# A change to a kernel

A Trainium2 kernel in raw Bass. Each change is traced through the code before it is run; then its result is given, and at the end why.

## The inputs

From the reference program:

~~~python
D_MODEL = 1024
BATCH = 1
SEQ = 512
DEPTH = 2
N_MIXERS = 2
RMS_EPS = 1e-6
LN_EPS = 1e-5
CHUNK = 128
A_WIDTH = 2 * D_MODEL
A_GROUPS = 8
A_GROUP_DIM = A_WIDTH // A_GROUPS
B_WIDTH = 3 * D_MODEL // 2
B_HEADS = 12
B_HEAD_DIM = B_WIDTH // B_HEADS
CONV_WIDTH = 4
RG_C = 8.0
N_A_LAYERS = (DEPTH + 1) // 2
N_B_LAYERS = DEPTH // 2
DEPTH_2 = 1
N_MEM = 256
EPS = 1e-6
FOX_HEADS = 8
FOX_HEAD_DIM = 64
FOX_WIDTH = FOX_HEADS * FOX_HEAD_DIM
Q_BLOCK = 128
GDN_HEADS = 4
GDN_HEAD_DIM = 128
GDN_WIDTH = GDN_HEADS * GDN_HEAD_DIM
CHUNK_2 = 64
MIX_WIDTH = FOX_WIDTH + GDN_WIDTH
IN_PROJ_SIZES = (FOX_WIDTH, FOX_WIDTH, FOX_WIDTH, FOX_HEADS,
                 GDN_WIDTH, GDN_WIDTH, GDN_WIDTH, GDN_WIDTH, GDN_HEADS, GDN_HEADS)
IN_PROJ_WIDTH = sum(IN_PROJ_SIZES)
SPLIT_POINTS = tuple(np.cumsum(IN_PROJ_SIZES)[:-1].tolist())
MEM_HEADS = 4
MEM_HEAD_DIM = D_MODEL // MEM_HEADS
D_FF = 2816
FFN_RESIDUAL_WEIGHT = 0.5
_drawn_inputs = setup_inputs
def setup_inputs(seed=0):
    out = dict(first_inputs(seed))
    for name, value in second_inputs(seed + 1).items():
        if name != "x":
            out[name + "_2"] = value
    return out
def setup_inputs(seed=0):
    import zlib
    import numpy as np
    out = dict(_drawn_inputs(seed))
    spreads = {}
    factors = {'a_ln_w': 3.056,
     'a_ln_b': 7.842,
     'b_gate_a_b': 8.0,
     'b_gate_x_b': 8.0,
     'ffn1_pre_norm_2': 3.209,
     'ffn1_post_norm_2': 4.552,
     'gdn_out_norm_2': 5.106,
     'mix_post_norm_2': 4.205,
     'mem_pre_norm_2': 4.91,
     'mem_kv_norm_2': 3.409,
     'mem_post_norm_2': 17.773,
     'ffn2_pre_norm_2': 87.209,
     'ffn2_post_norm_2': 158.943}
    for name, (base, spread) in spreads.items():
        noise = np.random.default_rng([zlib.crc32(name.encode()), seed]).standard_normal(out[name].shape)
        drawn = base * np.exp(spread * noise) if base else spread * noise
        out[name] = __import__('jax').numpy.asarray(drawn.astype(out[name].dtype))
    for name, factor in factors.items():
        out[name] = (out[name] * factor).astype(out[name].dtype)
    return out
~~~

## The kernel

This version passes the check below. Parts that the changes do not touch are left out, as marked.

~~~python
from contextlib import ExitStack
import numpy as np
import concourse.bass as bass
from concourse import mybir
F32 = mybir.dt.float32
F32R = mybir.dt.float32r
I32 = mybir.dt.int32
ALU = mybir.AluOpType
ACT = mybir.ActivationFunctionType
AX = mybir.AxisListType
P = 128
SEQ = 512
TOK = SEQ // P
D = 1024
KD = D // P
# ... lines 16 to 35 left out
VEC_SIZES = (
# ... lines 37 to 39 left out
    ("gconv", 4 * 3 * GH), ("out_norm", 1), ("mem_pre", KD), ("mem_kv", KD), ("mem_post", KD),
    ("ffn2_pre", KD), ("ffn2_post", KD), ("small_bias", 1), ("a_log", 1),
# ... lines 42 to 55 left out
PHASES = [
# ... lines 57 to 61 left out
    Phase("ffn2_up", 22, 16), Phase("ffn2_down", 8, 22),
# ... lines 63 to 66 left out
    for ph in phases:
        ph.base = base
        base += ph.rounds
        assert ph.rounds % 2 == 0
def rounds(eng, ph, body, step=None, last_apart=False):
    before = step.n if step else 0
    for parity in range(2):
        body(parity, parity, 0)
    if ph.rounds > 2:
        per_pair = step.n - before if step else 0
        if ph.rounds // 2 - last_apart > 1:
            with eng.Fori(1, ph.rounds // 2 - last_apart) as pair:
                if per_pair:
                    step.at = pair * per_pair + before
                for parity in range(2):
                    body(pair * 2 + parity, parity, pair)
        if step:
            assert step.n == before + 2 * per_pair, "a pair's steps differ from the peeled pair's"
            step.at = step.n = before + per_pair * (ph.rounds // 2)
        if last_apart:
            for parity in range(2):
                body(ph.rounds - 2 + parity, parity, ph.rounds // 2 - 1)
def wait_alone(eng, sem, value, passed):
    eng.wait_ge(sem, value)
    if not isinstance(value, int):
        eng.sem_inc(passed, 1)
def _members(kind, *parts):
    return [(f"{name}_{kind}", n) for name, n in parts]
STATS = ("s0", 1), ("s1", 1), ("s2", 1), ("s2b", 1), ("m", 1), ("f1", 1), ("s3", 1), ("mx", 1), ("s4", 1), ("mo", 1), ("s5", 1), ("f2", 1)
SPLITS = ("s0", KD), ("s1", KD), ("s2", KD), ("m", KD), ("s3", KD), ("m2", KD), ("s4", KD), ("s5", KD)
SQUARES = ("s0", KD), ("s1", KD), ("s2", 2 * KD), ("m", KD), ("s3", KD), ("s4", KD), ("s5", KD)
# ... lines 98 to 107 stand in the diff
    *([(f"b_{b}", n * KB), (f"g_{g}", n * 3 * GH)] for b, g, n in (("xb", "xb", 1), ("xc0", "c0", 1), ("taps", "taps", 2), ("xc", "conv", 1))),
    *(_members(kind, ("fx", FOXH * TOK), ("ma", MH * TOK)) for kind in ("s", "nm", "e", "p", "t", "pt")),
    [("causal", 2), ("masks", 26)], [("b_thg", KB), ("g_th", 4 * GH)], [("b_sg", KB), ("fx_r", FOXH * TOK)],
    [("raw_first0", 16), ("mem_in", 32)], [("raw_first1", 16), ("stored", 16 * KD)],
    [("fx_o", FOXH), ("ma_o", 2 * MH)], [("fx_hi", FOXH // 2), ("ma_hi", 2 * MH)], [("fx_lo", FOXH // 2), ("ma_lo", 2 * MH)],
]
class Sems:
    def __init__(self, nc, ctx):
        self.nc, self.ctx, self.made, self.key, self.start = nc, ctx, {}, {}, {}
        for members in SHARED:
            total = 0
            for name, n in members:
                self.key[name], self.start[name] = members[0][0], total
                total += n
    def __call__(self, name):
        key = self.key.get(name, name)
        if key not in self.made:
            self.made[key] = self.ctx.enter_context(self.nc.semaphore(key))
        return self.made[key]
    def due(self, name, value):
        return self(name), value + self.start.get(name, 0)
class Chain:
    def __init__(self, eng, sem):
        self.eng, self.sem, self.at, self.n = eng, sem, 0, 0
    def __call__(self, instruction):
        instruction.then_inc(self.sem, 1)
        self.at = self.at + 1
        self.n += 1
        self.eng.wait_ge(self.sem, self.at)
def first(r):
    return isinstance(r, int) and r == 0
def build(nc, dram, out, phases=PHASES, dump=None):
# ... lines 140 to 142 left out
    with ctx:
# ... lines 144 to 149 left out
        F = place("branch_out", 32, [KD, SEQ])
        YAT = 48
# ... lines 152 to 155 left out
        RB = place("rms_rows", 202, [SEQ])
# ... lines 157 to 164 left out
        PS = [ctx.enter_context(nc.psum_tensor(f"bank{i}", [P, SEQ], F32))[:, :] for i in range(8)]
        S = Sems(nc, ctx)
# ... lines 167 to 186 left out
        Y_H = place("ffn_y_hi", YAT, [KF, SEQ], F32R)
        Y_L = place("ffn_y_lo", YAT + 44, [KF, SEQ], F32R)
        def sp_loads(sp):
            for ph in phases:
                src = dram[ph.name]
                def body(r, parity, pair, ph=ph, src=src):
                    if isinstance(r, int) and ph.base + r == 0:
                        at = 0
                        for j, n in enumerate(ph.units):
                            sp.dma_start(RAW[:, 0, at:at + n, :].rearrange("p t n -> p (t n)"), src[0][:, at * P:(at + n) * P]).then_inc(S(f"raw_first{j}"), 16)
                            at += n
                        return
                    if not (isinstance(r, int) and ph.base + r < 2):
                        sp.wait_ge(units_ready, 4 * (ph.base - 1) + 4 * r)
                    sp.dma_start(RAW[:, parity, 0:ph.tiles, :].rearrange("p t n -> p (t n)"), src[r]).then_inc(S(f"raw{parity}"), 16)
                rounds(sp, ph, body)
        def split_unit(pool, ph, r, j, parity):
            n, at = ph.units[j], sum(ph.units[:j])
            hi, lo = WH[:, SLOT[j]:SLOT[j] + n, :], WL[:, SLOT[j]:SLOT[j] + n, :]
            raw = RAW[:, parity, at:at + n, :]
            if not (isinstance(r, int) and ph.base + r == 0):
                wait(pool, units_used, 4 * (ph.base - 1) + j + 1 + 4 * r)
            nc.gpsimd.tensor_scalar(hi, raw, 1.0, 0.0, ALU.mult, ALU.add).then_inc(S("units_hi"), 1)
            pool.wait_ge(*due("units_hi", 4 * ph.base + j + 1 + 4 * r))
            nc.gpsimd.tensor_tensor(lo, raw, hi.bitcast(F32), ALU.subtract).then_inc(units_ready, 1)
        def loaded(pool, ph, parity, pair):
            pool.wait_ge(*due(f"raw{parity}", pair * 16 + (8 * ph.base + 16 * parity)))
        def pool_split(pool):
            for ph in phases:
                if ph.name == "gdn_qkv":
# ... lines 217 to 223 stand in the diff
                    pool_causal_mask(pool)
                elif ph.name == "mix_out":
# ... lines 226 to 234 stand in the diff
                    for j in range(4):
# ... lines 236 to 243 stand in the diff
            for j in js:
                pe.wait_ge(units_ready, ph.used(r, j))
                for t in range(ph.units[j]):
                    if ready:
                        ready(k)
                    wh, wl = WH[:, SLOT[j] + t, :], WL[:, SLOT[j] + t, :]
                    nc.tensor.matmul(ps, wh, xh[:, k, :], start=k == 0, stop=False)
                    nc.tensor.matmul(ps, wl, xh[:, k, :], start=False, stop=False)
                    last = nc.tensor.matmul(ps, wh, xl[:, k, :], start=False, stop=k == last_k)
                    k += 1
                last.then_inc(units_used, 1)
        def tile_pair(pe, ph, banks, xh, xl, ready):
            for k in range(KD):
                ready(k)
                for i in range(2):
                    j, t = 2 * i + k // 4, k % 4
                    if t == 0:
                        pe.wait_ge(units_ready, ph.used(0, j))
                    wh, wl = WH[:, SLOT[j] + t, :], WL[:, SLOT[j] + t, :]
                    nc.tensor.matmul(banks[i], wh, xh[:, k, :], start=k == 0, stop=False)
                    nc.tensor.matmul(banks[i], wl, xh[:, k, :], start=False, stop=False)
                    last = nc.tensor.matmul(banks[i], wh, xl[:, k, :], start=False, stop=k == KD - 1)
                    if j == 0 and t == 3:
                        last.then_inc(units_used, 1)
            last.then_inc(units_used, 3)
        def token_tiles(pe, ph, r, parity, banks, xh, xl, ready=None, free=None):
            for j in range(4):
                k = 4 * parity + j
                pe.wait_ge(units_ready, ph.used(r, j))
                if ready:
# ... lines 274 to 292 left out
        def pe_spread(pe, name, diag, ps, n=SEQ):
            pe.wait_ge(*due(f"{name}_diag", 1))
            nc.tensor.matmul(ps[:, 0:n], ONES[:, :], diag, start=True, stop=True).then_inc(S(f"{name}_rows"), 1)
# ... lines 296 to 307 left out
        def dve_column(dve, step, name, ps, width, eps, n=TOK, col=None):
# ... lines 309 to 314 left out
        def dve_diag(dve, step, name, diag, n=TOK, at=0):
            col = bank_cols(n, at)
            nc.vector.tensor_tensor(
                diag.rearrange("p (a b) -> p a b", b=P),
                IDENT[:, :].unsqueeze(1).to_broadcast([P, n, P]),
                col.unsqueeze(2).to_broadcast([P, n, P]), ALU.mult).then_inc(S(f"{name}_diag"), 1)
        def act_split(act, name, k, parity, src, gain, ready, sq_scales=(None,)):
# ... lines 322 to 329 left out
        def dve_split(dve, name, k, parity, src, gain, accs):
# ... lines 331 to 333 left out
            for q, acc in enumerate(accs):
# ... lines 335 to 337 left out
                if first(k):
# ... lines 339 to 344 left out
        def act_rows(act, name, ps, dst, n=SEQ):
            wait(act, *due(f"{name}_rows", 1))
            nc.scalar.activation(dst, ps[:, 0:n], ACT.Copy).then_inc(S(f"{name}_rb"), 1)
# ... lines 348 to 379 left out
        def pe_a_v(pe):
            def body(r, parity, pair):
                def ready(k):
                    if isinstance(r, int) and r < 2:
                        pe.wait_ge(*due("s0_lo", k + 1))
                def free(i):
                    if not isinstance(r, int):
                        pe.wait_ge(*due("a_v_free", pair * 4 + (i - 3)))
                token_tiles(pe, PV, r, parity, PS[0:4], XH, XL, ready, free)
                if first(r):
                    pe.wait_ge(*due("ones", 1))
                    pe_sum(pe, "s0", ACC, PS[7])
                elif isinstance(r, int):
                    pe_spread(pe, "s0", DIAG, PS[6])
            rounds(pe, PV, body)
        def act_a_v(act):
            def body(r, parity, pair):
                if parity:
                    if isinstance(r, int):
                        wait(act, *due("s0_diag", 1))
                    wait(act, units_used, PV.used(r, 3))
                    for i in range(TOK):
                        nc.scalar.activation(A_V[:, i, bass.ds(pair * SEQ, SEQ)], PS[i], ACT.Gelu_apprx_tanh, scale=COL[:, i:i + 1]).then_inc(S("a_v_free"), 1)
                    if isinstance(r, int):
                        act_rows(act, "s0", PS[6], RB[:, :])
# ... lines 405 to 407 left out
            def body(r, parity, pair):
                if parity:
                    for i in range(TOK):
                        dve.wait_ge(*due("a_v_free", pair * 4 + (i + 1)))
                        step(nc.vector.bn_stats(BN[:, i, pair, :], A_V[:, i, bass.ds(pair * SEQ, SEQ)]))
# ... lines 413 to 418 left out
        def pe_a_ug(pe):
# ... lines 420 to 424 left out
            def body(r, parity, pair):
                for i, read in enumerate(("a_tu", "a_tg")):
                    bank_free(pe, read, r)
                    feature_tile(pe, PU, r, (2 * i, 2 * i + 1), PS[2 * parity + i], XH, XL)
                pe.wait_ge(*due("a_vn", r + 1))
                if not (isinstance(r, int) and r < 2):
                    pe.wait_ge(*due("a_s_read", r - 1))
                elif first(r):
                    pe.wait_ge(*due("ws_sums_copied", 2))
                for n in range(TOK):
                    last = nc.tensor.matmul(PS[4 + parity][:, n * P:(n + 1) * P], A_VN[:, parity, n, :], A_WS[:, pair, :], start=True, stop=True)
                last.then_inc(S("a_spatial"), 1)
# ... lines 437 to 441 left out
            def body(r, parity, pair):
                wait(act, *due("a_tu", r + 1))
                nc.scalar.activation(T[:, 3, :], T[:, 0, :], ACT.Gelu_apprx_tanh).then_inc(S("a_gu"), 1)
                wait(act, *due("a_tg", r + 1))
                nc.scalar.activation(T[:, 4, :], T[:, 1, :], ACT.Tanh, scale=0.5).then_inc(S("a_th"), 1)
                wait(act, *due("a_y", r + 1))
                nc.scalar.activation(A_YH[:, r, :], T[:, 5, :], ACT.Copy).then_inc(S("a_yh"), 1)
            rounds(act, PU, body)
        def dve_a_ug(dve, step):
# ... lines 451 to 453 left out
            def body(r, parity, pair):
# ... lines 455 to 460 left out
                nc.vector.tensor_tensor(T[:, 0, :], PS[2 * parity], RB[:, :], ALU.mult).then_inc(S("a_tu"), 1)
                dve.wait_ge(units_used, PU.used(r, 3))
                nc.vector.tensor_tensor(T[:, 1, :], PS[2 * parity + 1], RB[:, :], ALU.mult).then_inc(S("a_tg"), 1)
# ... lines 464 to 478 left out
        def pe_a_out(pe):
            pe.wait_ge(*due("a_tg", PU.rounds))
            def body(r, parity, pair):
                bank_free(pe, "a_x", r)
                feature_tile(pe, PO, r, range(4), PS[parity], A_YH, A_YL,
                             (lambda k: pe.wait_ge(*due("a_yl", k + 1))) if first(r) else None)
# ... lines 485 to 492 left out
            def body(r, parity, pair):
                dve.wait_ge(units_used, PO.used(r, 3))
                nc.vector.tensor_tensor(X[:, r, :], PS[parity], X[:, r, :], ALU.add).then_inc(S("a_x"), 1)
                dve_split(dve, "s1", r, parity, X[:, r, :], vec("norm1", r), [(PS[5], ACC)])
# ... lines 497 to 501 left out
        def log1p_exp_neg_abs(dve, step, name, out_, x, e, s2):
# ... lines 503 to 505 left out
            step(nc.vector.tensor_scalar(s2, e, 2.0, None, ALU.add))
            step(nc.vector.reciprocal(s2, s2))
            step(nc.vector.tensor_tensor(e, e, s2, ALU.mult))
            step(nc.vector.tensor_tensor(s2, e, e, ALU.mult))
            step(nc.vector.tensor_scalar(out_, s2, 1.0 / 17, None, ALU.mult))
            for n in (15, 13, 11, 9, 7, 5, 3):
                step(nc.vector.scalar_tensor_tensor(out=out_, in0=out_, scalar=1.0 / n, in1=s2, op0=ALU.add, op1=ALU.mult))
# ... lines 513 to 534 left out
        def pe_b_in(pe):
# ... lines 536 to 542 left out
            def body(r, parity, pair):
                if first(r):
                    pe.wait_ge(*due("a_x", PO.rounds))
                    tile_pair(pe, PB, PS[0:2], XH, XL, lambda k: pe.wait_ge(*due("s1_lo", k + 1)))
                    pe_sum(pe, "s1", ACC, PS[7])
                    return
                bank_free(pe, "b_xb", r)
                feature_tile(pe, PB, r, (0, 1), PS[2 * parity], XH, XL)
                second = isinstance(r, int) and r == 1
                if second:
                    pe_spread(pe, "s1", DIAG, PS[6])
                else:
                    gates(r - 1, 1 - parity)
                bank_free(pe, "b_tg", r)
                feature_tile(pe, PB, r, (2, 3), PS[2 * parity + 1], XH, XL)
                if second:
                    gates(0, 0)
# ... lines 560 to 563 left out
        def act_b_in(act):
            def gate_activations(r, parity):
                wait(act, *due("b_gates", 2 * r + 1))
                if not first(r):
# ... lines 568 to 581 left out
            def side_and_root(r, parity):
                wait(act, *due("b_tg", r + 1))
                if not first(r):
# ... lines 585 to 587 left out
                if not first(r):
                    wait(act, *due("b_scan", r))
                nc.scalar.activation(SQ_, A2_, ACT.Sqrt).then_inc(S("b_mult"), 1)
            def body(r, parity, pair):
                if first(r):
                    wait(act, *due("gates_in", 16))
                    act_rows(act, "s1", PS[6], RB[:, :])
                wait(act, *due("b_xb", r + 1))
                nc.scalar.activation(B_XC[:, parity, :], B_XB[:, parity, XB0:XB0 + SEQ], ACT.Identity,
                                     scale=V_[:, bass.ds(VEC["conv"] + 3 * KB + r, 1)], bias=V_[:, bass.ds(VEC["conv_b"] + r, 1)]).then_inc(S("b_xc0"), 1)
                if not (isinstance(r, int) and r < 2):
                    wait(act, *due("b_gates", 2 * r - 2))
                nc.scalar.activation(B_ST[:, parity, :, :], B_GW[:, r, :, :], ACT.Copy).then_inc(S("b_stage"), 1)
                if not first(r):
                    gate_activations(r - 1, 1 - parity)
                    if not (isinstance(r, int) and r == 1):
                        round_y(r - 2)
                    side_and_root(r - 1, 1 - parity)
# ... lines 606 to 611 left out
        def dve_b_in(dve, step):
            dve_column(dve, step, "s1", PS[7][:, 0:4], D, RMS_EPS)
            dve_diag(dve, step, "s1", DIAG)
            def side(r, parity):
                dve.wait_ge(units_used, PB.used(r, 3))
                nc.vector.tensor_tensor(B_TG[:, parity, :], PS[2 * parity + 1], RB[:, :], ALU.mult).then_inc(S("b_tg"), 1)
# ... lines 618 to 628 left out
            def scan(r, parity):
                if not first(r):
# ... lines 631 to 648 left out
            def side_gate(r, parity):
                if not first(r):
# ... lines 651 to 653 left out
            def body(r, parity, pair):
                if first(r):
                    dve.wait_ge(*due("s1_rb", 1))
                dve.wait_ge(units_used, PB.used(r, 1))
                nc.vector.tensor_tensor(B_XB[:, parity, XB0:XB0 + SEQ], PS[2 * parity], RB[:, :], ALU.mult).then_inc(S("b_xb"), 1)
                second = isinstance(r, int) and r == 1
                if not first(r):
                    side(r - 1, 1 - parity)
                    if not second:
                        scan(r - 2, parity)
                conv(r, parity)
                if not first(r):
                    input_term(r - 1, 1 - parity)
                    if not second:
                        low_y(r - 2)
                    root_term(r - 1)
                    side_gate(r - 1, 1 - parity)
# ... lines 671 to 681 left out
        def pe_b_out(pe):
# ... lines 683 to 691 left out
            def body(r, parity, pair):
                if first(r):
# ... lines 694 to 699 left out
                elif isinstance(r, int) and r == 1:
# ... lines 701 to 710 left out
        def act_b_out(act):
            rounds(act, PBO, lambda r, parity, pair: act_split(
                act, "s2", r, parity, X[:, r, :], NG[:, bass.ds(r, 1)], lambda: wait(act, *due("b_x", r + 1)),
                (None, vec("normf", r))))
        def dve_b_out(dve, step):
            def body(r, parity, pair):
                dve.wait_ge(units_used, PBO.used(r, 3))
                nc.vector.tensor_tensor(X[:, r, :], PS[parity], X[:, r, :], ALU.add).then_inc(S("b_x"), 1)
                dve.wait_ge(*due("b_x", r + 1))
                dve_split(dve, "s2", r, parity, X[:, r, :], NG[:, bass.ds(r, 1)], [(PS[4], ACC), (PS[5], ACC2)])
            rounds(dve, PBO, body, last_apart=True)
        def pe_ffn_up(pe, f, stat, before_bank, after_sum):
            ph = PH[f"{f}_up"]
            def body(r, parity, pair):
                if first(r):
                    pe.wait_ge(*due(before_bank[0], before_bank[1]))
                    tile_pair(pe, ph, PS[0:2], XH, XL, lambda k: pe.wait_ge(*due(f"{stat}_lo", k + 1)))
                    after_sum(0)
                    return
                for i, read in enumerate((f"{f}_tg", f"{f}_tu")):
                    bank_free(pe, read, r)
                    feature_tile(pe, ph, r, (2 * i, 2 * i + 1), PS[2 * parity + i], XH, XL)
                    if isinstance(r, int) and r == 1 and i == 0:
                        after_sum(1)
# ... lines 735 to 737 left out
            def body(r, parity, pair):
                wait(act, *due(f"{f}_tg", r + 1))
                nc.scalar.activation(T[:, 2, :], T[:, 0, :], ACT.Silu).then_inc(S(f"{f}_sg"), 1)
                wait(act, *due(f"{f}_y", r + 1))
                nc.scalar.activation(Y_H[:, r, :], T[:, 3, :], ACT.Copy).then_inc(S(f"{f}_yh"), 1)
            rounds(act, ph, body)
        def dve_ffn_up(dve, step, f):
            ph = PH[f"{f}_up"]
            def body(r, parity, pair):
                dve.wait_ge(units_used, ph.used(r, 1))
                nc.vector.tensor_tensor(T[:, 0, :], PS[2 * parity], RB[:, :], ALU.mult).then_inc(S(f"{f}_tg"), 1)
                dve.wait_ge(units_used, ph.used(r, 3))
                nc.vector.tensor_tensor(T[:, 1, :], PS[2 * parity + 1], RB[:, :], ALU.mult).then_inc(S(f"{f}_tu"), 1)
                dve.wait_ge(*due(f"{f}_tu", r + 1))
                dve.wait_ge(*due(f"{f}_sg", r + 1))
                nc.vector.tensor_tensor(T[:, 3, :], T[:, 1, :], T[:, 2, :], ALU.mult).then_inc(S(f"{f}_y"), 1)
                dve.wait_ge(*due(f"{f}_yh", r + 1))
                nc.vector.tensor_tensor(Y_L[:, r, :], T[:, 3, :], Y_H[:, r, :].bitcast(F32), ALU.subtract).then_inc(S(f"{f}_yl"), 1)
            rounds(dve, ph, body)
        def act_branch_tile(act, n, k, parity, src, to=F):
# ... lines 758 to 761 left out
        SUM_BANK = {"f1": 6, "mx": 6, "mo": 5, "f2": 5}
        def dve_branch_tile(dve, n, k, parity):
            bank = PS[SUM_BANK[n]]
            dve.wait_ge(*due(f"{n}_sq", k + 1))
            if first(k):
# ... lines 767 to 771 left out
        def pe_ffn_down(pe, f, n, after=None):
            ph = PH[f"{f}_down"]
            def body(r, parity, pair):
                if first(r):
                    pe.wait_ge(*due(f"{f}_tu", PH[f"{f}_up"].rounds))
                bank_free(pe, f"{n}_sq", r)
                feature_tile(pe, ph, r, range(4), PS[parity], Y_H, Y_L,
                             (lambda k: pe.wait_ge(*due(f"{f}_yl", k + 1))) if first(r) else None)
                if after and isinstance(r, int):
                    after(r)
            rounds(pe, ph, body)
        def act_ffn_down(act, f, n, after=None):
            ph = PH[f"{f}_down"]
            def body(r, parity, pair):
                wait(act, units_used, ph.used(r, 3))
                act_branch_tile(act, n, r, parity, PS[parity])
                if after and isinstance(r, int):
                    after(r)
            rounds(act, ph, body)
        def dve_ffn_down(dve, step, f, n, after=None):
            def body(r, parity, pair):
                dve_branch_tile(dve, n, r, parity)
                if after and isinstance(r, int) and r < 2:
                    after(r)
            rounds(dve, PH[f"{f}_down"], body, last_apart=True)
            dve_column(dve, step, n, PS[7][:, 0:4], D, RMS_EPS)
            dve_diag(dve, step, n, DIAG)
        def dve_residual(dve, step, n, k, gain, weight, f, pooled=False):
            t = PS[7]
            step(nc.vector.scalar_tensor_tensor(out=t, in0=f[:, k, :], scalar=vec(gain, k), in1=PS[6], op0=ALU.mult, op1=ALU.mult))
            nc.vector.scalar_tensor_tensor(out=X[:, k, :], in0=t, scalar=weight, in1=X[:, k, :], op0=ALU.mult, op1=ALU.add).then_inc(S(f"{n}_x"), 1)
            dve.wait_ge(*x_ready(n, k, pooled))
        POOL_TILES = (2, 4, 7)
        def pool_residuals(pool, n, gain, weight, f):
            for k in POOL_TILES:
                pool.wait_ge(*due(f"{n}_f", k + 1))
                nc.gpsimd.tensor_scalar(f[:, k, :], f[:, k, :], vec(gain, k), weight, ALU.mult, ALU.mult).then_inc(S("pool_scaled"), 1)
            pool.wait_ge(*due(f"{n}_rb", 1))
            pool.wait_ge(*due("pool_scaled", base_of[n] + len(POOL_TILES)))
            for i, k in enumerate(POOL_TILES):
# ... lines 812 to 818 stand in the diff
            if k in POOL_TILES:
                return due("pool_x", base_of[n] // 2 + POOL_TILES.index(k) + 1)
            return due(f"{n}_x", k + 1 - sum(q < k for q in POOL_TILES))
        def dve_join(dve, step, n, gain, weight, nxt, next_gain, bank, f=F, pooled=False):
            dve.wait_ge(*due(f"{n}_rb" if pooled else f"{n}_rows", 1))
            for k in range(KD + 1):
                if k < KD and not (pooled and k in POOL_TILES):
                    dve_residual(dve, step, n, k, gain, weight, f, pooled)
                if k >= 1:
                    dve.wait_ge(*x_ready(n, k - 1, pooled))
                    dve_split(dve, nxt, k - 1, (k - 1) % 2, X[:, k - 1, :], vec(next_gain, k - 1), [(bank, ACC)])
        def act_join(act, n, nxt, next_gain, before=None, pooled=False):
            for k in range(KD):
                if before:
                    before(k)
                act_split(act, nxt, k, k % 2, X[:, k, :], vec(next_gain, k), lambda: wait(act, *x_ready(n, k, pooled)))
        C2, CF = bank_cols(TOK), bank_cols(TOK, 1)
        def pe_between(pe, i):
            if i == 0:
                pe.wait_ge(*due("s2_added", 2 * KD))
                for q, acc in enumerate((ACC, ACC2)):
                    for t in range(TOK):
                        last = nc.tensor.matmul(PS[7][:, 4 * q + t:4 * q + t + 1], acc[:, t * P:(t + 1) * P], ONES[:, 0:1], start=True, stop=True)
                last.then_inc(S("s2_sum"), 1)
            else:
                pe_spread(pe, "s2", T[:, 0, :], PS[6])
                pe_spread(pe, "s2b", T[:, 1, :], PS[5])
        def dve_between(dve, step):
            dve_column(dve, step, "s2", PS[7][:, 0:4], D, RMS_EPS, col=SM[:, 4:8])
            x, x_bank = SM[:, 20:24], PS[7][:, 96:100]
# ... lines 849 to 853 left out
            dve_diag(dve, step, "s2", T[:, 0, :])
            dve_diag(dve, step, "s2b", T[:, 1, :], at=1)
# ... lines 856 to 860 left out
        def act_between(act):
            act_rows(act, "s2b", PS[5], RB[:, :])
# ... lines 863 to 891 left out
        def act_mem_norm(act, r):
            if r == 1:
                act_rows(act, "m", PS[4], MROW, n=MEM)
# ... lines 895 to 910 left out
        def pe_mem_keys(pe):
            def body(r, parity, pair):
                if first(r):
                    pe.wait_ge(*due("m_lo", KD))
                for i in range(2):
                    if not (isinstance(r, int) and r < 2):
                        pe.wait_ge(*due("mk", r * 2 + (i - 3)))
                    feature_tile(pe, PMK, r, (2 * i, 2 * i + 1), key_bank(2 * parity + i), MK_HI, MK_LO)
                if first(r):
                    pe_sum(pe, "f1", ACC, PS[7])
                elif isinstance(r, int) and r == 1:
                    pe_spread(pe, "f1", DIAG, PS[6])
# ... lines 923 to 926 left out
        def act_mem_keys(act):
# ... lines 928 to 934 left out
            act_join(act, "f1", "s3", "mix_pre", before)
# ... lines 936 to 976 left out
        def pe_mix_in(pe):
            def fox_v(r, parity, pair):
                if first(r):
# ... lines 980 to 982 left out
                if first(r):
# ... lines 984 to 995 left out
            def fox_qk(r, parity, pair):
                if first(r):
                    pe.wait_ge(*due("rows_x", 1))
                elif isinstance(r, int) and r == 1:
# ... lines 1000 to 1026 left out
        def dve_mix_read(dve, t):
            ph, r, i = mix_tile(t)
            dve.wait_ge(units_used, ph.used(r, 2 * i + 1))
            if t < NCONV:
                if t >= 2:
                    dve.wait_ge(*due("g_conv", t - 1))
                nc.vector.tensor_tensor(G_XB[t % 2][:, 8:8 + SEQ], PS[5 + t % 2], RB[:, :], ALU.mult).then_inc(S("g_xb"), 1)
            else:
                if t >= NCONV + 2:
                    dve.wait_ge(*due("g_zs", t - NCONV - 1))
                nc.vector.tensor_tensor(T[:, 4 + t % 2, :], PS[5 + t % 2], RB[:, :], ALU.mult).then_inc(S("g_z"), 1)
# ... lines 1038 to 1062 left out
        def act_mix_in(act):
# ... lines 1064 to 1067 left out
            act_rows(act, "s3", PS[6], RB[:, :])
# ... lines 1069 to 1071 left out
            act_exp_neg(act, "rows", T[:, 4, :])
            act.wait_ge(*due("cols_t", 1))
            nc.scalar.activation(COLS[:, :, 0:100], PS[5].rearrange("p (t c) -> p t c", t=TOK)[:, :, 0:100], ACT.Copy).then_inc(S("cols"), 1)
        def pe_cols(pe):
            pe.wait_ge(*due("rows", 1))
# ... lines 1077 to 1079 left out
        def dve_mix_in(dve, step):
# ... lines 1081 to 1085 left out
            step(nc.vector.tensor_tensor(X_, PS[1], RB[:, :], ALU.mult))
# ... lines 1087 to 1091 left out
            log1p_exp_neg_abs(dve, step, "rows", LP, X_, E_, S2_)
# ... lines 1093 to 1104 left out
            nc.vector.tensor_tensor(R_[e, :].rearrange("p (n c) -> p n c", c=CH), chunks[:, :, CH - 1:CH].to_broadcast([GH, SEQ // CH, CH]), chunks, ALU.subtract).then_inc(S("rows"), 1)
            def fox_qk(r, parity, pair):
                dve.wait_ge(units_used, PFQ.used(r, 1))
                nc.vector.scalar_tensor_tensor(out=FQ[:, r, :], in0=PS[2 * parity], scalar=FOXD ** -0.5, in1=RB[:, :], op0=ALU.mult, op1=ALU.mult).then_inc(S("fq"), 1)
                dve.wait_ge(units_used, PFQ.used(r, 3))
                nc.vector.tensor_tensor(FK[:, r, :], PS[2 * parity + 1], RB[:, :], ALU.mult).then_inc(S("fk"), 1)
# ... lines 1111 to 1115 left out
        def pe_fox(pe):
            pe.wait_ge(*due("fk", PFQ.rounds))
            for i in range(STEPS + 5):
                h, qt = divmod(i, TOK)
                if i < STEPS:
# ... lines 1121 to 1124 left out
                    n, rows = (qt + 1) * P, slice(64 * (h % 2), 64 * (h % 2) + 64)
                    if i >= 2:
                        pe.wait_ge(*due("fx_sv", i - 1))
                    nc.tensor.matmul(PS[i % 2][:, 0:n], FQ[rows, h // 2, qt * P:(qt + 1) * P], FK[rows, h // 2, 0:n], start=True, stop=True).then_inc(S("fx_s"), 1)
# ... lines 1129 to 1149 left out
        def dve_fox(dve, step):
# ... lines 1151 to 1153 left out
            for i in range(STEPS + 1):
# ... lines 1155 to 1175 left out
                elif i % 2 == 0 and 1 <= t <= NCONV:
# ... lines 1177 to 1199 left out
        def act_fox(act):
            MXC, SUMC = SC[:, 0:32], SC[:, 32:64]
            for i in range(STEPS + 3):
# ... lines 1203 to 1217 left out
                elif i % 2 and 0 <= t < NTILES:
# ... lines 1219 to 1282 left out
        def pe_gdn_products(pe):
            pe.wait_ge(*due("fx_e", STEPS))
            pe_norms(pe, "gl", "gl_sq", 8, 32)
            for h in range(GH):
                if h >= 2:
                    pe.wait_ge(*due("g_er", h - 1))
                elif h == 0:
# ... lines 1290 to 1400 left out
        def pe_levels(pe):
            for n, b in enumerate(LEVELS):
                for p in range(TOK):
# ... lines 1404 to 1407 left out
                    elif m >= 2:
# ... lines 1409 to 1594 left out
        F2 = place("branch_out_2", YAT, [KD, SEQ])
# ... lines 1596 to 1602 left out
        def pe_branch(pe, ph, n, ready=None):
            def body(r, parity, pair):
                for i in range(2):
                    if not (isinstance(r, int) and r < 2):
                        pe.wait_ge(*due(f"{n}_sq", r * 2 + (i - 3)))
                    feature_tile(pe, ph, r, (2 * i, 2 * i + 1), PS[2 * parity + i], XH, XL, ready if first(r) and i == 0 else None)
            rounds(pe, ph, body)
        def act_branch(act, ph, n, to):
            def body(r, parity, pair):
                for i in range(2):
                    wait(act, units_used, ph.used(r, 2 * i + 1))
                    if not (isinstance(r, int) and r == 0):
                        wait(act, *due(f"{n}_added", r * 2 + (i - 1)))
                    nc.scalar.activation(to[:, r * 2 + i, :], PS[2 * parity + i], ACT.Copy).then_inc(S(f"{n}_f"), 1)
                    nc.scalar.activation(T[:, i, :], PS[2 * parity + i], ACT.Square).then_inc(S(f"{n}_sq"), 1)
            rounds(act, ph, body)
        def dve_branch(dve, ph, n):
            def body(r, parity, pair):
                for i in range(2):
                    bank = PS[SUM_BANK[n]]
                    dve.wait_ge(*due(f"{n}_sq", r * 2 + (i + 1)))
                    if first(r) and i == 0:
                        nc.vector.tensor_copy(bank, T[:, i, :]).then_inc(S(f"{n}_added"), 1)
                    else:
                        dve.wait_ge(*due(f"{n}_added", r * 2 + i))
                        to = ACC if isinstance(r, int) and r == ph.rounds - 1 and i == 1 else bank
                        nc.vector.tensor_tensor(to, bank, T[:, i, :], ALU.add).then_inc(S(f"{n}_added"), 1)
# ... lines 1630 to 1641 left out
        def pe_mem_kv(pe):
            def values(r, parity, pair):
                if first(r):
# ... lines 1645 to 1649 left out
                if first(r):
                    pe_sum(pe, "mx", ACC, PS[7])
                elif isinstance(r, int) and r == 1:
                    pe_spread(pe, "mx", DIAG, PS[6])
            rounds(pe, PMV, values)
            def queries(r, parity, pair):
                if first(r):
# ... lines 1657 to 1667 left out
        def act_mem_kv(act):
# ... lines 1669 to 1673 left out
            act_join(act, "mx", "s4", "mem_pre", lambda k: values(1) if k == 4 else None)
            act_rows(act, "s4", PS[6], RB[:, :])
        def dve_mem_kv(dve, step):
            dve_column(dve, step, "mx", PS[7][:, 0:4], D, RMS_EPS)
            dve_diag(dve, step, "mx", DIAG)
            dve_join(dve, step, "mx", "mix_post", 1.0, "s4", "mem_pre", PS[3], f=F2)
# ... lines 1680 to 1682 left out
            def queries(r, parity, pair):
                for i in range(2):
                    dve.wait_ge(units_used, PMQ.used(r, 2 * i + 1))
                    nc.vector.scalar_tensor_tensor(out=MQ[:, r * 2 + i, :], in0=PS[2 * parity + i], scalar=MHD ** -0.5, in1=RB[:, :], op0=ALU.mult, op1=ALU.mult).then_inc(S("mq"), 1)
# ... lines 1687 to 1763 left out
        full = reached("ffn2_down")
        @block.sync
        def _(sp):
            sp_loads(sp)
            last = {"a_out": "a_x", "b_out": "b_x", "ffn1_down": "f1_x", "mix_out": "mx_x", "mem_o": "mo_x", "ffn2_down": "f2_x"}[end]
            for k in range(KD):
                sp.wait_ge(*(x_ready("f2", k, True) if full else due(last, k + 1)))
# ... lines 1771 to 1773 left out
        def _(pool):
            pool_setup(pool)
            pool_split(pool)
            if full:
                pool_residuals(pool, "f2", "ffn2_post", 0.5, F)
        @block.tensor
        def _(pe):
# ... lines 1781 to 1786 left out
            if reached("ffn1_down"):
                pe_ffn_up(pe, "ffn1", "s2", ("b_x", KD), lambda i: pe_between(pe, i))
                pe_ffn_down(pe, "ffn1", "f1", lambda r: pe_mem_norm(pe, r))
                pe_mem_keys(pe)
            if reached("mix_out"):
# ... lines 1792 to 1797 left out
                pe_branch(pe, PMO, "mx", lambda k: pe.wait_ge(*due("mx_lo", max(k - 3, 1))))
            if reached("mem_o"):
                pe_mem_kv(pe)
                pe_mem_attention(pe)
                pe_branch(pe, PMEMO, "mo", lambda k: pe.wait_ge(*due("ma_lo", k + 1)))
                pe_sum(pe, "mo", ACC, PS[7])
                pe_spread(pe, "mo", DIAG, PS[6])
            if reached("ffn2_down"):
                def between(i):
                    if i == 0:
                        pe_sum(pe, "s5", ACC, PS[7])
                    else:
                        pe_spread(pe, "s5", DIAG, PS[6])
                pe_ffn_up(pe, "ffn2", "s5", ("mo_sq", KD), between)
                pe_ffn_down(pe, "ffn2", "f2")
                pe_sum(pe, "f2", ACC, PS[7])
                pe_spread(pe, "f2", DIAG, PS[6])
        @block.scalar
        def _(act):
            act_setup(act)
            act_lru_cols(act)
            act_a_v(act)
            act_a_ug(act)
            act_a_out(act)
            if reached("b_out"):
                act_b_loads(act)
                act_b_in(act)
                act_b_out(act)
            if reached("ffn1_down"):
                act_between(act)
                act_ffn_up(act, "ffn1")
                act_mem_squares(act)
                act_ffn_down(act, "ffn1", "f1", lambda r: act_mem_norm(act, r))
                act_mem_keys(act)
            if reached("mix_out"):
                act_mix_in(act)
                act_fox(act)
                act_gdn_products(act)
                act_levels(act)
                act_chunks(act)
                act_mem_prepare(act)
                act_branch(act, PMO, "mx", F2)
            if reached("mem_o"):
# ... lines 1841 to 1848 stand in the diff
                act_ffn_down(act, "ffn2", "f2")
                act_rows(act, "f2", PS[6], RB[:, :])
        @block.vector
        def _(dve):
            step = Chain(dve, S("vector_steps"))
            dve_setup(dve, step)
            dve_lru_cols(dve, step)
            dve_a_v(dve, step)
            dve_a_ug(dve, step)
            dve_a_out(dve, step)
            if reached("b_out"):
                dve_b_in(dve, step)
                dve_b_out(dve, step)
            if reached("ffn1_down"):
                dve_between(dve, step)
                dve_ffn_up(dve, step, "ffn1")
                dve_mem_squares(dve)
                dve_ffn_down(dve, step, "ffn1", "f1", lambda r: dve_mem_norm(dve, step, r))
                dve_join(dve, step, "f1", "ffn1_post", 0.5, "s3", "mix_pre", PS[0])
            if reached("mix_out"):
                dve_mix_in(dve, step)
                dve_fox(dve, step)
                dve_gdn_products(dve, step)
                dve_levels(dve, step)
                dve_chunks(dve, step)
                dve_mem_prepare(dve)
                dve_branch(dve, PMO, "mx")
            if reached("mem_o"):
                dve_mem_kv(dve, step)
                dve_mem_attention(dve, step)
# ... lines 1879 to 1885 stand in the diff
                dve.wait_ge(*due("s5_rb", 1))
                dve_ffn_up(dve, step, "ffn2")
                dve_ffn_down(dve, step, "ffn2", "f2")
                dve.wait_ge(*due("f2_rb", 1))
                for k in range(KD):
                    if k not in POOL_TILES:
                        dve_residual(dve, step, "f2", k, "ffn2_post", 0.5, F, True)
    return nc
def _cols(w, m):
    k = w.shape[0] // P
    return w[:, m * P:(m + 1) * P].reshape(k, P, P).transpose(1, 0, 2)
def _tiles(w, order):
    return np.stack([np.concatenate([_cols(w, a), _cols(w, b)], 1).reshape(P, -1) for a, b in order])
def _singles(w):
    return np.stack([_cols(w, m).reshape(P, -1) for m in range(w.shape[1] // P)])
def _moving(w):
    n = w.shape[1] // 512
    return w.reshape(2, 4, P, n, 512).transpose(3, 0, 2, 1, 4).reshape(2 * n, P, 4 * 512)
def _vec(v):
    return v.reshape(-1, P).T
def layout(i):
    a = {}
    a["x"] = i["x"][0].T.reshape(KD, P, SEQ).transpose(1, 0, 2)
    w = i["a_w_in"][0]
    a["a_v"] = _moving(w[:, AW:2 * AW])
    a["a_ug"] = _tiles(w, [(m, 2 * KA + m) for m in range(KA)])
    a["a_out"] = _singles(i["a_w_out"][0])
    a["a_w_s"] = i["a_w_s"][0].transpose(2, 0, 1)
    a["a_b_s"] = i["a_b_s"][0].reshape(-1)
    w = i["b_w_in"][0]
    a["b_in"] = _tiles(w, [(m, KB + m) for m in range(KB)])
# ... lines 1917 to 1943 left out
    vecs = {
# ... lines 1945 to 1950 left out
        "mem_pre": i["mem_pre_norm_2"][0], "mem_kv": i["mem_kv_norm_2"][0], "mem_post": i["mem_post_norm_2"][0],
        "ffn2_pre": i["ffn2_pre_norm_2"][0], "ffn2_post": i["ffn2_post_norm_2"][0],
# ... lines 1953 to 1966 left out
~~~

## The check

Each version is built for the chip and then run in the instruction-level simulator with its race detector on. The run must end, and the outputs must be finite and agree with the reference within bounds. A version can fail by a data race, a semaphore race, a deadlock, NaN or inf, wrong values, a read of memory that it has not written, or a refusal by the build. The simulator fills memory that was never written with NaN and refuses most reads of bytes that still belong to an earlier tile. The race detector takes semaphore waits and drains, with what follows from them, as order. Queue order serves between TensorE's matmuls and transposes, except in the row-tile case below; on another engine it does not order a compute instruction's write after an earlier compute instruction's read, whatever the distance. It also counts as data races, when nothing orders them, two engines on one PSUM bank and 32-partition quadrant, reads included; two matmuls from different row tiles of one tiling mode into one bank and quadrant; and two Pool instructions in which different Q7 cores both read or both write the same 16 partitions, the cores being counted from each operand's start partition. A wait on an engine's compute instruction covers its earlier compute instructions. Most reads of SBUF or PSUM bytes last written under another tensor's name are refused, padding included.

## Change 1, to the kernel above

~~~diff
--- before.py
+++ after.py
@@ -98,10 +98,10 @@
 BRANCHES = ("f1", KD), ("mx", KD), ("mo", KD), ("f2", KD)
 FFNS = ("a", KA), ("ffn1", KF), ("ffn2", KF)
 SHARED = [
-    _members("sum", *(s for s in STATS if s[0] != "s2b")), _members("diag", *STATS), _members("rows", *STATS), _members("rb", *(s for s in STATS if s[0] not in ("s2", "f1", "mx"))),
+    _members("sum", *(s for s in STATS if s[0] != "s2b")), _members("diag", *STATS), _members("rows", *STATS), _members("rb", *(s for s in STATS if s[0] not in ("s2", "f1", "mx", "mo"))),
     _members("hi", *SPLITS), _members("lo", *SPLITS), _members("sq", *SQUARES), _members("added", *SQUARES),
     *(_members(kind, *BRANCHES) for kind in ("f", "sq", "added")),
-    _members("x", ("f1", KD), ("mx", KD), ("mo", KD - 3), ("f2", KD - 3)),
+    _members("x", ("f1", KD), ("mx", KD), ("mo", KD), ("f2", KD - 3)),
     *(_members(kind, *FFNS) for kind in ("tg", "tu", "y", "yh", "yl")),
     _members("sg", *FFNS[1:]), _members("neg", ("lam", 1), ("rows", 1)), _members("exp", ("lam", 1), ("rows", 1)),
     *(_members(kind, ("gl", 2 * GH), ("go", GH)) for kind in ("sq", "sums", "diags", "spread", "scaled")),
@@ -217,7 +217,6 @@
                     pool_fox(pool)
                 if ph.name in ("gdn_qkv", "gdn_z"):
                     continue
-                after_first = None
                 if ph.name == "a_ug":
                     pool_causal_w_s(pool)
                 elif ph.name == "fox_qk":
@@ -226,9 +225,7 @@
                     pool_fox_lo(pool)
                     pool_levels(pool)
                     pool_gates(pool)
-                elif ph.name == "ffn2_up":
-                    after_first = lambda: pool_residuals(pool, "mo", "mem_post", 1.0, F2)
-                def body(r, parity, pair, ph=ph, after_first=after_first):
+                def body(r, parity, pair, ph=ph):
                     very_first = isinstance(r, int) and ph.base + r == 0
                     if not very_first:
                         loaded(pool, ph, parity, pair)
@@ -236,8 +233,6 @@
                         if very_first:
                             pool.wait_ge(*due(f"raw_first{j}", 16))
                         split_unit(pool, ph, r, j, parity)
-                    if first(r) and after_first:
-                        after_first()
                 rounds(pool, ph, body)
         def feature_tile(pe, ph, r, js, ps, xh, xl, ready=None):
             k, last_k = 0, sum(ph.units[j] for j in js) - 1
@@ -812,7 +807,7 @@
                 nc.gpsimd.tensor_tensor(f[:, k, :], f[:, k, :], RB[:, :], ALU.mult).then_inc(S("pool_scaled"), 1)
                 pool.wait_ge(*due("pool_scaled", base_of[n] + len(POOL_TILES) + i + 1))
                 nc.gpsimd.tensor_tensor(X[:, k, :], f[:, k, :], X[:, k, :], ALU.add).then_inc(S("pool_x"), 1)
-        base_of = {"mo": 0, "f2": 2 * len(POOL_TILES)}
+        base_of = {"f2": 0}
         def x_ready(n, k, pooled):
             if not pooled:
                 return due(f"{n}_x", k + 1)
@@ -1841,8 +1836,7 @@
                 act_mem_kv(act)
                 act_mem_attention(act)
                 act_branch(act, PMEMO, "mo", F2)
-                act_rows(act, "mo", PS[6], RB[:, :])
-                act_join(act, "mo", "s5", "ffn2_pre", pooled=full)
+                act_join(act, "mo", "s5", "ffn2_pre")
             if reached("ffn2_down"):
                 act_rows(act, "s5", PS[6], RB[:, :])
                 act_ffn_up(act, "ffn2")
@@ -1879,7 +1873,7 @@
                 dve_branch(dve, PMEMO, "mo")
                 dve_column(dve, step, "mo", PS[7][:, 0:4], D, RMS_EPS)
                 dve_diag(dve, step, "mo", DIAG)
-                dve_join(dve, step, "mo", "mem_post", 1.0, "s5", "ffn2_pre", PS[4], f=F2, pooled=full)
+                dve_join(dve, step, "mo", "mem_post", 1.0, "s5", "ffn2_pre", PS[4], f=F2)
             if reached("ffn2_down"):
                 dve_column(dve, step, "s5", PS[7][:, 0:4], D, RMS_EPS)
                 dve_diag(dve, step, "s5", DIAG)
~~~

### Trace

1. The hunks, in order.
 - SHARED: "mo" leaves the `rb` group, and `x` gives mo `KD` increments instead of `KD - 3`.
 - `pool_split`: three parts of one edit remove `after_first`, so Pool no longer runs `pool_residuals(pool, "mo", ...)` after the first ffn2_up round.
 - `base_of` becomes `{"f2": 0}`, which touches `pool_scaled` and `pool_x`.
 - Scalar: `act_rows(act, "mo", PS[6], RB)` goes, and `act_join` for mo becomes unpooled.
 - Vector: `dve_join` for mo becomes unpooled, touching F2, PS[6], PS[7] and X tiles 2, 4, 7.

2. `rb` offsets. The remaining members are s0 0, s1 1, s2b 2, m 3, s3 4, s4 5, s5 6, f2 7. Scalar's `act_rows` calls come in that order: s0 in a_v, s1 in b_in, s2b in `act_between`, m in `act_mem_norm`, s3, s4, s5, f2. Vector's `dve.wait_ge(*due("s5_rb", 1))` therefore asks for 7, which is the seventh increment. `f2_rb` asks for 8. Does a printed line still ask for `mo_rb`? `dve_join` takes it only if pooled, and `pool_residuals` is now called with "f2" alone. None is left.

3. `x` offsets: f1 0, mx 8, mo 16, f2 24. Unpooled, mo makes one `.then_inc(S(f"{n}_x"), 1)` for each of k = 0..7, so the semaphore goes 17..24. For f2, Vector runs k = 0,1,3,5,6, giving 25..29. `x_ready("f2", 3, True)` is `due("f2_x", 4 - 1)` = 27, and k = 3 is the third increment. For k = 6 it is 7 - 2 = 5, giving 29, the fifth. With a build that ends at mem_o, `due("mo_x", k + 1)` reaches 24, also met. Only Vector increments this semaphore, so no other increment can meet these waits.

4. `pool_scaled` and `pool_x` with base 0. Three scalings give 1..3, and the wait `base_of[n] + 3` is 3. Then i = 0 multiplies by RB, giving 4, and waits for 0 + 3 + 1 = 4; i = 2 reaches 6 and waits for 6. `pool_x` rises 1..3. `x_ready("f2", 7, True)` is `0 // 2 + 2 + 1` = 3. These match, since nobody increments either name earlier any more.

5. Vector on PS[6]. `dve_join` now waits `mo_rows` 1, incremented by PE's `pe_spread(pe, "mo", DIAG, PS[6])` matmul, and then reads PS[6] as `in1`. Can another engine be on that bank? The former Scalar reader of PS[6] for mo is deleted, so the two readers no longer need separating. PE's next write there is `pe_spread(pe, "s5", DIAG, PS[6])`, which waits on `s5_diag`. That is a Vector increment issued after the whole join, and a wait on it covers the earlier Vector reads. Closed.

6. Vector on PS[7]. For each k, `step(...)` writes PS[7] and waits; the second instruction reads PS[7], increments `mo_x` and is followed by `dve.wait_ge(*x_ready(n, k, pooled))`. At k = 0 the wait is 17, at k = 4 it is 21, at k = 7 it is 24. So the next k's write follows the earlier read by a semaphore, which matters because queue order alone does not serve. Could the first write hit PS[7] while `dve_diag` still reads its column, if that lies there? `mo_rows` follows `mo_diag`, so that read has ended. Does PE's `pe_sum` for s5 rewrite PS[7] too early? `pe_sum`'s own lines are left out. The printed feed is tile_pair's `ready(7)`, which waits `s5_lo` 8, before `between(0)` calls the sum. The last s5 split comes after the residual for k = 7, which was waited for at 24. Scalar's or Vector's eighth s5 step needs `mo_x` 24, so PS[7]'s last read lies behind it.

7. Operands. The first instruction has F2 in SBUF and PS[6] in PSUM; the second has PS[7] and X. Each has one PSUM tensor, and the Trainium skill's PSUM page limits a VectorE instruction to one PSUM tensor input. Outputs are float32.

8. F2 supply. Scalar writes `to[:, r * 2 + i, :]`, then increments `mo_sq` on the Square. Vector's branch waits `mo_sq` up to 8, which covers the earlier copies. Previously Pool scaled tiles 2, 4, 7 in place; now all eight are read as Scalar left them, and `vec("mem_post", k)`, the row in PS[6] and weight 1.0 are applied by Vector. The product is the same, so values hold.

9. F2 shares bytes with `ffn_y_hi`, both at `YAT`. Scalar writes `Y_H` in ffn2_up only after `ffn2_y`, a Vector increment later than the join. Pool no longer reads F2 at all. No overlap in time remains.

10. Scalar lost the wait on `mo_rows`. Does its first s5 split now run early against T, XH or XL? Its inner lines are left out, but it is handed `lambda: wait(act, *x_ready(n, k, pooled))`, which for k = 0 asks `mo_x` 17. That increment follows Vector's branch reads of T, its wait on `mo_rows`, and therefore PE's mem_o matmuls that read XH and XL. The lost order is contained in the new wait. The lambda is called in its own trip, so k is right.

11. RB. The old mo write is gone. Before the s5 write, RB holds the s4 rows, read by Vector for `mq`. `act_rows` for s5 waits `s5_rows`, behind `s5_diag`, a later Vector instruction. No printed reader expects mo rows in RB: the Pool multiplication for mo was the only one.

12. Deadlock. Vector runs residual k, then split k - 1; Scalar's split k - 1 needs `mo_x` for k - 1, already incremented. At k = 8 only the split runs. Pool's ffn2_up rounds now wait only on loads and `units_used`, so one cross-engine dependence vanished and none was added to Pool.

13. X before f2. Pool adds into X tiles 2, 4, 7 after `f2_rb`. This comes from Scalar after its s5 reads and, through `f2_diag`, after Vector's mo writes and s5 reads.

14. Weighing. No fault was found. The riskiest new access is Vector's repeated write of PS[7] over all eight tiles beside PS[6], closed by the `x_ready` wait in `dve_residual` and the `mo_rows` wait. The renumbered counters agree by hand. The forecast is a pass, with a small remainder for the omitted bodies of `act_split` and `pe_sum`.

Verdict before the run: it passes the check (chance of passing: 95 in 100).

### Result

The version passed the check. It also gave the right result on a Trainium2 chip.

## Why change 1 passed

A near version failed with a data race:

~~~text
RaceCondition: Single-core race (core 0)
WRITE(residual_49) without proper synchronization with prior op READ(residual_49) that updates raw_first1 to 32, but this WRITE only waited on raw_first1 >= 16. The prior op is SDMA packets on HWDGE queue of SP (qSPDynamicHW) engines 0,1,2,3,4,5,6,7,8,9,10,11,12,13,14,15 (#151 on engine 0).
Prior Instruction I-582 :  SP DMACopy wait:S[f1_x]>=22 out=[dt.float32@out_set:[[4096, 128], [1, 512]]] in=[dt.float32@residual_49_set:[[4096, 128], [1, 512]]] queue=qSPDynamicHW mode=Copy oob_is_err=True cce_op=AluOpType.bypass single_packet=False ant_dge_precooked=True  update:S[raw_first1]+=16
[cut]
~~~

From that version to this one:

~~~diff
--- before.py
+++ after.py
@@ -102,5 +102,5 @@
     _members("hi", *SPLITS), _members("lo", *SPLITS), _members("sq", *SQUARES), _members("added", *SQUARES),
     *(_members(kind, *BRANCHES) for kind in ("f", "sq", "added")),
-    _members("x", ("f1", KD), ("mx", KD), ("mo", KD - 3), ("f2", KD - 3)),
+    _members("x", ("f1", KD), ("mx", KD), ("mo", KD), ("f2", KD - 3)),
     *(_members(kind, *FFNS) for kind in ("tg", "tu", "y", "yh", "yl")),
     _members("sg", *FFNS[1:]), _members("neg", ("lam", 1), ("rows", 1)), _members("exp", ("lam", 1), ("rows", 1)),
~~~

Removing the pooled path makes Vector finish all eight mo tiles, so mo adds eight increments to the shared semaphore instead of five. `dve_residual` does `.then_inc(S(f"{n}_x"), 1)` for every mo tile. The line that keeps the count right is `_members("x", ("f1", KD), ("mx", KD), ("mo", KD), ("f2", KD - 3))`: mo takes 17 to 24, and the first f2 value is 25.

The near version kept `("mo", KD - 3)`. There f2 started at 21, so SP's wait for output tile 0 was `S[f1_x]>=22`, as the message prints. Mo's sixth increment already makes 22, before ffn2 has run. SP's DMA could then read X tile 0 while nothing ordered the f2 addition after that read. The message reports an unordered write of `residual_49`. The writer is cut off; likely it is Vector's f2 residual into `X[:, 0, :]`, since the store raises raw_first1 to 32, the first step after the 16 of the initial load. A real run of that version on a chip is not run.

The starting kernel had `KD - 3` safely, because Pool counted its three mo tiles in `pool_x`.

The rule comes from the code: `Sems` adds the sizes of the earlier members to each wait.

The trace in hindsight. The forecast was right. Step 3 decided it: it counted mo as 17 to 24 and f2 as 25 to 29, which is exactly what the near version had wrong.

False: step 12, "now wait only on loads and `units_used`": `split_unit` also waits on `units_hi`. Pool raises that semaphore itself, so the deadlock argument stands.

Steps 6 and 10 leaned on the left-out bodies of `pe_sum` and `act_split`; the result settles both for this version. Step 14 called the PS[7] writes the riskiest access, while the shared count was the place the near version broke.

To carry over. When a change moves tiles from one engine's counter to another's in a semaphore shared by several stages, recount the declared size of that stage against the increments actually made, and check the first wait of the next stage: a size too small lets it pass early.
